# A change to a kernel

A Trainium2 kernel in raw Bass. Each change is traced through the code before it is run; then its result is given, and at the end why.

## The inputs

From the reference program:

~~~python
D_MODEL = 1024
BATCH = 1
SEQ = 512
DEPTH = 1
HEAD_DIM = 64
MOBA_HEADS = 8
MOBA_BLOCK = 256
MOBA_TOPK = 3
SWA_Q_HEADS = 8
SWA_KV_HEADS = 2
SWA_WINDOW = 128
N_REL_BUCKETS = 32
REL_MAX_DISTANCE = 2048
D_FF = 4 * D_MODEL
Q_CHUNK = 128
NORM_EPS = 1e-6
MOBA_WIDTH = MOBA_HEADS * HEAD_DIM
SWA_Q_WIDTH = SWA_Q_HEADS * HEAD_DIM
SWA_KV_WIDTH = SWA_KV_HEADS * HEAD_DIM
N_ATTN_HEADS = MOBA_HEADS + SWA_Q_HEADS
IN_WIDTH = 3 * MOBA_WIDTH + SWA_Q_WIDTH + 2 * SWA_KV_WIDTH + 2 * D_MODEL
kernel_name = "hybrid_moba_swa_gated_block"
_drawn_inputs = setup_inputs
def setup_inputs(seed: int = 0) -> dict:
    key = jax.random.key(seed)
    ks = jax.random.split(key, 20)
    f32 = jnp.float32
    nrm = lambda k, shape, s: jax.random.normal(k, shape, f32) * s
    return {
        "x": nrm(ks[0], (BATCH, SEQ, D_MODEL), 1.0),
        "rel_bias": nrm(ks[1], (N_REL_BUCKETS, N_ATTN_HEADS), 0.5),
        "g_mix": 1.0 + nrm(ks[2], (DEPTH, D_MODEL), 0.02),
        "w_in": nrm(ks[3], (DEPTH, D_MODEL, IN_WIDTH), D_MODEL ** -0.5),
        "b_gate": nrm(ks[4], (DEPTH, 2 * D_MODEL), 0.02),
        "q_norm_a": 1.0 + nrm(ks[5], (DEPTH, HEAD_DIM), 0.02),
        "k_norm_a": 1.0 + nrm(ks[6], (DEPTH, HEAD_DIM), 0.02),
        "q_norm_b": 1.0 + nrm(ks[7], (DEPTH, HEAD_DIM), 0.02),
        "k_norm_b": 1.0 + nrm(ks[8], (DEPTH, HEAD_DIM), 0.02),
        "sinks": nrm(ks[9], (DEPTH, SWA_Q_HEADS), 0.5),
        "w_branch_a": nrm(ks[10], (DEPTH, MOBA_WIDTH, D_MODEL), MOBA_WIDTH ** -0.5),
        "w_branch_b": nrm(ks[11], (DEPTH, SWA_Q_WIDTH, D_MODEL), SWA_Q_WIDTH ** -0.5),
        "w_out": nrm(ks[12], (DEPTH, D_MODEL, D_MODEL), D_MODEL ** -0.5),
        "g_ffn": 1.0 + nrm(ks[13], (DEPTH, D_MODEL), 0.02),
        "w_ff1": nrm(ks[14], (DEPTH, D_MODEL, D_FF), D_MODEL ** -0.5),
        "w_ff2": nrm(ks[15], (DEPTH, D_FF, D_MODEL), D_FF ** -0.5),
    }
def setup_inputs(seed=0):
    import zlib
    import numpy as np
    out = dict(_drawn_inputs(seed))
    spreads = {}
    factors = {'g_mix': 8.0,
     'b_gate': 8.0,
     'q_norm_a': 8.0,
     'k_norm_a': 8.0,
     'q_norm_b': 8.0,
     'k_norm_b': 8.0,
     'sinks': 29.841,
     'g_ffn': 8.669}
    for name, (base, spread) in spreads.items():
        noise = np.random.default_rng([zlib.crc32(name.encode()), seed]).standard_normal(out[name].shape)
        drawn = base * np.exp(spread * noise) if base else spread * noise
        out[name] = __import__('jax').numpy.asarray(drawn.astype(out[name].dtype))
    for name, factor in factors.items():
        out[name] = (out[name] * factor).astype(out[name].dtype)
    return out
~~~

## The kernel

This version passes the check below. Parts that the changes do not touch are left out, as marked.

~~~python
import numpy as np
import concourse.bass as bass
from concourse import mybir
from contextlib import ExitStack
D, S, HD, DFF = 1024, 512, 64, 4096
P = 128
KT = D // P
QT = S // P
NBUCKET, MAXDIST, WINDOW = 32, 2048, 128
# ... lines 10 to 16 stand in the diff
G_OUT = G_BRANCH + N_BRANCH
G_FF = G_OUT + N_OUT
CHUNKS = 4
PER_CHUNK = 16
N_SLABS = G_FF + CHUNKS * PER_CHUNK
LATE = G_BRANCH + 2
LOOP_FROM = LATE + 2
RAW, WS = 4, 2
# ... lines 25 to 39 stand in the diff
    ctx = ExitStack()
    with ctx:
        def sb(name, shape, dt):
            return ctx.enter_context(nc.sbuf_tensor(name, shape, dt))
        def sem(name):
            return ctx.enter_context(nc.semaphore(name))
        w_raw = sb("w_raw", [P, RAW, D], F32)
        w_hi, w_lo = sb("w_hi", [P, WS, D], R), sb("w_lo", [P, WS, D], R)
        x_hi, x_lo = sb("x_hi", [P, KT, S], R), sb("x_lo", [P, KT, S], R)
        qk_hi, qk_lo = sb("qk_hi", [P, 13, S], R), sb("qk_lo", [P, 13, S], R)
        v_parts = sb("v_parts", [P, 5, QT, 4, HD], R)
        store = sb("store", [P, 16, S], F32)
        pt_hi, pt_lo = sb("pt_hi", [P, QT, S], R), sb("pt_lo", [P, QT, S], R)
        y_both = sb("y_both", [P, S], F32)
        probs = sb("probs", [P, 4, S], F32)
        bias_m = sb("bias_m", [P, 4, S], F32)
        r_all = sb("r_all", [P, S], F32)
        ident = sb("ident", [P, P], F32)
        ones = sb("ones", [P, 1], F32)
        head_ones = pt_lo[:, 1, 0:P]
        par = sb("par", [P, N_PAR], F32)
        softmax = sb("softmax", [P, 3, 8], F32)
        neg, den, rec = (softmax[:, j, :] for j in range(3))
        bank = [ctx.enter_context(nc.psum_tensor(f"bank{i}", [P, 512], F32)) for i in range(8)]
        xsq = [store[:, j, :] for j in (8, 9, 10, 11)]
# ... lines 65 to 73 stand in the diff
        tabw = probs[0:NBUCKET + 1, 2, 0:NH]
        tmp_a, tmp_b = probs[:, 0, :], probs[:, 1, :]
        arrived = [sem(f"slab_arrived{i}") for i in range(RAW)]
        x_arrived = [sem(f"x_arrived{i}") for i in range(KT)]
        par_arrived = sem("par_arrived")
        tab_arrived = sem("tab_arrived")
# ... lines 80 to 82 left out
        const_ready, ident_ready = sem("const_ready"), sem("ident_ready")
        par_ready = sem("par_ready")
        w_hi_ready, w_lo_ready = sem("w_hi_ready"), sem("w_lo_ready")
        slab_done = sem("slab_done")
# ... lines 87 to 92 left out
        ms_done, ms_ready, r_root_ready, r_ready = (sem(n) for n in ("ms_done", "ms_ready", "r_root_ready", "r_ready"))
        tab_done, tab_copied = sem("tab_done"), sem("tab_copied")
        pre_ready, pre_v_ready = sem("pre_ready"), sem("pre_v_ready")
        sq_ready, ss_done, ss_read = sem("sq_ready"), sem("ss_done"), sem("ss_read")
        sq_lo_ready = sem("sq_lo_ready")
        root_ready, fix_ready = sem("root_ready"), sem("fix_ready")
        qk_hi_ready, qk_lo_ready = sem("qk_hi_ready"), sem("qk_lo_ready")
        vt_done, v_hi_ready, v_lo_ready = sem("vt_done"), sem("v_hi_ready"), sem("v_lo_ready")
# ... lines 101 to 109 left out
        x2_arrived = [sem(f"x2_arrived{i}") for i in range(KT)]
# ... lines 111 to 117 left out
        def qk_count(slab):
            return sum(kind != "v" for kind in QKV_KIND[:slab])
        def v_count(slab):
            return sum(kind == "v" for kind in QKV_KIND[:slab])
# ... lines 122 to 128 stand in the diff
        HEADS = [slice(0, HD), slice(HD, P)]
        def units(step):
            p, qt = step // QT, QT - 1 - step % QT
            return [(2 * step + e, 2 * p + e, e, qt) for e in range(2)]
# ... lines 133 to 138 left out
        def branch_banks(n):
            return (bank[3], bank[1]) if n % 2 else (bank[0], bank[4])
# ... lines 141 to 147 left out
        def _(sp):
# ... lines 149 to 159 left out
            def load_rest(g):
                sp.dma_start(w_raw[:, g, FIRST * P:D], slabs[g][:, FIRST * P:D]).then_inc(arrived[g], 16)
            def load_bias(i):
# ... lines 163 to 166 left out
                at, n = (T_B, 2 * P) if i < 8 else (T_A, S)
                src = bass.AP(tensor=tab_dram.tensor, offset=i * N_TAB + at, ap=[[1, P], [1, n]])
                sp.dma_start(bias_m[:, i % 4, 0:n], src).then_inc(bias_arrived[i % 4], 16)
            sp.dma_start(par[:, :], params).then_inc(par_arrived, 16)
            for k in range(KT):
                sp.dma_start(store[:, k, :], x_t[k]).then_inc(x_arrived[k], 16)
                if k == 0:
                    load_first(0)
                if k == 1:
                    load_rest(0)
            load_first(1)
            load_rest(1)
# ... lines 179 to 188 stand in the diff
                    load_bias(g - G_GATE - 3)
                    load_bias(g - G_GATE - 2)
                if G_BRANCH + 6 <= g < G_OUT + 6:
                    n = g - G_BRANCH - 6
                    sp.wait_ge(acc_read, read(G_BRANCH + n))
                    sp.dma_start(store[:, n, :], x_t[n]).then_inc(x2_arrived[n], 16)
# ... lines 195 to 202 left out
            for n in range(KT - 1):
                sp.wait_ge(out_ready, n + 1)
                sp.dma_start(out[n], store[:, 8 + n, :]).then_inc(out_stored, 16)
            for h, part in enumerate(HALF_TOKENS):
                sp.wait_ge(out_ready, KT + h)
                sp.dma_start(out[KT - 1][:, part], store[:, 8 + KT - 1, part]).then_inc(out_stored, 16)
            sp.wait_ge(out_stored, 16 * (KT + 1))
        @block.gpsimd
        def _(pool):
# ... lines 212 to 215 left out
            def split_lo(g, count):
                pool.wait_ge(w_hi_ready, count)
                pool.tensor_tensor(w_lo[:, g % WS, :], w_raw[:, g % RAW, :],
                                   w_hi[:, g % WS, :].bitcast(F32), ALU.subtract).then_inc(w_lo_ready, 1)
            for g in range(2):
                pool.wait_ge(w_hi_ready, 2 * g + 2)
                for k in range(FIRST, KT, FIRST):
                    part = slice(P * k, P * (k + FIRST))
                    pool.tensor_tensor(w_lo[:, g, part], w_raw[:, g, part], w_hi[:, g, part].bitcast(F32),
                                       ALU.subtract).then_inc(w_lo_ready if g and k + FIRST == KT else rest_ready, 1)
            def qk_split_lo(g):
                t, n = QKV_TILE[g], qk_count(g)
                pool.wait_ge(qk_hi_ready, n + 1)
                pool.tensor_tensor(qk_lo[:, t, :], pre[n % 2], qk_hi[:, t, :].bitcast(F32),
                                   ALU.subtract).then_inc(qk_lo_ready, 1)
            def normalise(step):
                for u, i, e, qt in units(step):
                    n = P * key_tiles(i, qt)[1]
                    pool.wait_ge(rec_ready, step + 1)
                    pool.tensor_scalar(probs[:, u % 4, 0:n], probs[:, u % 4, 0:n], rec[:, u % 8:u % 8 + 1], 1.0,
                                       ALU.mult, ALU.mult).then_inc(probs_ready, 1)
            def y_lo(p):
                pool.wait_ge(y_hi_ready, p + 1)
                pool.tensor_tensor(qk_lo[:, y_tile(p), :], y_both[:, :], qk_hi[:, y_tile(p), :].bitcast(F32),
# ... lines 240 to 248 stand in the diff
                if step >= 3 and step % 2:
                    s = G_GATE + 2 + (step - 3) // 2
                    split_lo(s, s + 3)
                if step >= 8 and step % 4 == 0:
# ... lines 253 to 259 left out
        def _(act):
            def split_hi(g, c=None):
                at = 0 if c is None else c * PER_CHUNK
                act.wait_ge(arrived[g % RAW], 16 * (g // RAW + 1) + (0 if c is None else c * (16 * PER_CHUNK // RAW)))
                if g >= WS:
                    act.wait_ge(slab_done, at + (g - WS + 1))
                act.activation(w_hi[:, g % WS, :], w_raw[:, g % RAW, :], ACT.Copy).then_inc(w_hi_ready, 1)
            def hi_part(g, part, loaded):
                act.wait_ge(loaded, 16)
                act.activation(w_hi[:, g, part], w_raw[:, g, part], ACT.Copy).then_inc(w_hi_ready, 1)
            act.preload_act_table_set("natural_log_exp_and_others")
            act.wait_ge(par_arrived, 16)
            for k in range(KT):
                if k == 1:
                    hi_part(0, slice(0, FIRST * P), first_arrived[0])
                if k == 2:
                    hi_part(0, slice(FIRST * P, D), arrived[0])
                act.wait_ge(x_arrived[k], 16)
                act.activation(x_hi[:, k, :], store[:, k, :], ACT.Copy,
                               scale=par[:, C_MIX + k:C_MIX + k + 1]).then_inc(x_hi_ready, 1)
            hi_part(1, slice(0, FIRST * P), first_arrived[1])
            hi_part(1, slice(FIRST * P, D), arrived[1])
            for k in range(KT):
                if k == 3:
                    split_hi(2)
                if k > 4:
# ... lines 286 to 299 stand in the diff
                act.activation(out_, out_, ACT.Exp, scale=-0.5).then_inc(ready, 1)
# ... lines 301 to 352 stand in the diff
                    if i < 8:
                        if u >= 4:
                            act.wait_ge(pt_done, u - 3)
                        act.activation(probs[:, u % 4, n:n + 1], par[:, C_SINK + i:C_SINK + i + 1],
                                       ACT.Copy).then_inc(sink_ready, 1)
# ... lines 358 to 363 left out
            def probs_t_hi(step):
                for u, i, e, qt in units(step):
                    nk = key_tiles(i, qt)[1]
                    act.wait_ge(pt_done, u + 1)
                    act.activation(pt_hi[:, u % 4, 0:P * nk], bank[5 + e][:, 0:P * nk], ACT.Copy).then_inc(pt_hi_ready, 1)
            def gate(n):
                for j in (n, 8 + n):
                    act.wait_ge(acc_read, read(G_GATE + j))
                    act.activation(store[:, j, :], store[:, j, :], ACT.Sigmoid,
                                   bias=par[:, C_BGATE + j:C_BGATE + j + 1]).then_inc(gate_ready, 1)
            def y_parts(p):
                for i in (2 * p, 2 * p + 1):
# ... lines 376 to 378 left out
                    act.activation(y_part(i), y_bank(i % 2)[HD:P, :], ACT.Copy).then_inc(y_part_ready, 1)
            def y_hi(p):
                act.wait_ge(y_sum_ready, 2 * p + 2)
                act.activation(qk_hi[:, y_tile(p), :], y_both[:, :], ACT.Copy).then_inc(y_hi_ready, 1)
            act.wait_ge(par_ready, 3)
# ... lines 384 to 390 stand in the diff
                    split_hi(G_GATE + 2 + (step - 2) // 2)
                if step >= 6 and step % 4 == 2:
                    y_parts(step // 4 - 1)
                if step >= 6 and step % 4 == 3:
                    y_hi(step // 4 - 1)
                if 0 < step < STEPS:
# ... lines 397 to 399 left out
            y_parts(NH // 2 - 1)
            y_hi(NH // 2 - 1)
            for n in range(N_BRANCH):
# ... lines 403 to 406 left out
                act.activation(x_hi[:, n, :], tmp_a, ACT.Copy).then_inc(m_hi_ready, 1)
            for n in range(N_OUT):
                act.wait_ge(acc_read, read(G_OUT + n))
                act.activation(qk_hi[:, n, :], store[:, n, :], ACT.Copy,
                               scale=par[:, C_FFN + n:C_FFN + n + 1]).then_inc(x1_hi_ready, 1)
# ... lines 412 to 414 left out
                act.activation((tmp_a, tmp_b)[n % 2] if n else r_all[:, :], store[:, n, :],
                               ACT.Square).then_inc(x1sq_ready, 1)
            def up(j, c, last=False):
                g = G_FF + j
                at = c * PER_CHUNK
                act.wait_ge(slab_done, at + (g + 1))
                act.activation(tmp_a, bank[g % 2][:, :], ACT.Relu).then_inc(relu_ready, 1)
# ... lines 422 to 426 left out
                act.activation(x_hi[:, j, :], tmp_b, ACT.Copy).then_inc(u_hi_ready, 1)
# ... lines 428 to 438 left out
        def _(dve):
            dve.memset(ones[:, :], 1.0 / D).then_inc(const_ready, 1)
# ... lines 441 to 444 left out
            last.then_inc(const_ready, 1)
            dve.memset(tabw[NBUCKET:NBUCKET + 1, :], MASK).then_inc(const_ready, 1)
            dve.wait_ge(par_arrived, 16)
            for a in (1, 3):
                col = par[:, C_NORM + a:C_NORM + a + 1]
                dve.tensor_scalar(col, col, HD ** -0.5, None, ALU.mult).then_inc(par_ready, 1)
            sinks = par[:, C_SINK:C_SINK + 8]
            dve.tensor_scalar(sinks, sinks, -1.0, None, ALU.mult).then_inc(par_ready, 1)
            def split_first(g):
                part = slice(0, FIRST * P)
                dve.wait_ge(w_hi_ready, 2 * g + 1)
                dve.tensor_tensor(w_lo[:, g, part], w_raw[:, g, part], w_hi[:, g, part].bitcast(F32),
                                  ALU.subtract).then_inc(first_ready, 1)
            for k in range(KT):
# ... lines 459 to 461 left out
                dve.scalar_tensor_tensor(out=x_lo[:, k, :], in0=store[:, k, :],
                                         scalar=par[:, C_MIX + k:C_MIX + k + 1],
                                         in1=x_hi[:, k, :].bitcast(F32), op0=ALU.mult,
                                         op1=ALU.subtract).then_inc(x_lo_ready, 1)
            split_first(1)
            for k in range(1, KT):
# ... lines 468 to 470 left out
                dve.tensor_tensor(x_sum, x_sum, xsq[k % 4], ALU.add).then_inc(xsum_ready, 1)
            def refine(out_, root_, square, x, ready, count):
                dve.scalar_tensor_tensor(out=out_, in0=square, scalar=-0.5, in1=x, op0=ALU.mult,
                                         op1=ALU.mult).then_inc(ready, 1)
                dve.wait_ge(ready, count - 1)
# ... lines 476 to 553 stand in the diff
                if qt == QT - 1:
                    dve.wait_ge(bias_arrived[i % 4], 16 * (i // 4 + 1))
                if u >= 4:
                    dve.wait_ge(pt_done, u - 3)
                dve.tensor_tensor_reduce(
                    out=probs[:, u % 4, 0:n], in0=bank[3 + e][:, 0:n], in1=bias_m[:, i % 4, 0:n],
                    scale=-1.0, scalar=par[:, C_SINK + i:C_SINK + i + 1] if i < 8 else 3e38,
                    op0=ALU.add, op1=ALU.min, accum_out=neg[:, u % 8:u % 8 + 1]).then_inc(max_ready, 1)
# ... lines 562 to 565 left out
            def probs_t_lo(u, i, e, qt):
                n = P * key_tiles(i, qt)[1]
                dve.wait_ge(pt_hi_ready, u + 1)
                dve.tensor_tensor(pt_lo[:, u % 4, 0:n], bank[5 + e][:, 0:n], pt_hi[:, u % 4, 0:n].bitcast(F32),
                                  ALU.subtract).then_inc(pt_lo_ready, 1)
            def gate_scale(j):
                dve.wait_ge(slab_done, G_GATE + j + 1)
                dve.tensor_tensor(store[:, j, :], bank[j % 2][:, :], r_all[:, :],
                                  ALU.mult).then_inc(acc_read, 1)
            def y_sums(p):
                for i in (2 * p, 2 * p + 1):
# ... lines 577 to 579 left out
                    dve.tensor_tensor(y_both[HEADS[i % 2], :], y_bank(i % 2)[0:HD, :], y_part(i),
                                      ALU.add).then_inc(y_sum_ready, 1)
            def y_lo(p):
                dve.wait_ge(y_hi_ready, p + 1)
                dve.tensor_tensor(qk_lo[:, y_tile(p), :], y_both[:, :], qk_hi[:, y_tile(p), :].bitcast(F32),
                                  ALU.subtract).then_inc(y_lo_ready, 1)
            dve.wait_ge(par_ready, 3)
# ... lines 587 to 602 left out
            for n in range(N_BRANCH):
                g = G_BRANCH + n
                dve.wait_ge(slab_done, g + 1)
# ... lines 606 to 608 left out
                dve.tensor_tensor(tmp_a, branch_banks(n)[1][:, :], store[:, n, :],
                                  ALU.mult).then_inc(part_ready, 1)
                dve.tensor_tensor(tmp_b, branch_banks(n)[0][:, :], store[:, 8 + n, :],
                                  ALU.mult).then_inc(acc_read, 1)
                if g + 2 == LATE:
                    dve.wait_ge(w_hi_ready, LATE + 3)
                    dve.wait_ge(w_lo_ready, LATE - 1)
                    dve.tensor_tensor(w_lo[:, LATE % WS, :], w_raw[:, LATE % RAW, :],
                                      w_hi[:, LATE % WS, :].bitcast(F32), ALU.subtract).then_inc(w_lo_ready, 1)
                dve.wait_ge(part_ready, n + 1)
                dve.wait_ge(acc_read, read(g))
                dve.tensor_tensor(tmp_a, tmp_a, tmp_b, ALU.add).then_inc(m_ready, 1)
                dve.wait_ge(m_hi_ready, n + 1)
                dve.tensor_tensor(x_lo[:, n, :], tmp_a, x_hi[:, n, :].bitcast(F32),
                                  ALU.subtract).then_inc(m_lo_ready, 1)
            for n in range(N_OUT):
                g = G_OUT + n
                dve.wait_ge(slab_done, g + 1)
                dve.wait_ge(x2_arrived[n], 16)
                dve.tensor_tensor(store[:, n, :], bank[5 + n % 2][:, :], store[:, n, :],
                                  ALU.add).then_inc(acc_read, 1)
                dve.memset(store[:, 8 + n, :], 0.0)
                dve.wait_ge(x1_hi_ready, n + 1)
                dve.scalar_tensor_tensor(out=qk_lo[:, n, :], in0=store[:, n, :],
                                         scalar=par[:, C_FFN + n:C_FFN + n + 1],
                                         in1=qk_hi[:, n, :].bitcast(F32), op0=ALU.mult,
                                         op1=ALU.subtract).then_inc(x1_lo_ready, 1)
                if n:
# ... lines 637 to 639 left out
                    dve.tensor_tensor(r_all[:, :], r_all[:, :], (tmp_a, tmp_b)[n % 2],
                                      ALU.add).then_inc(x1sum_ready, 1)
            def up(j, c):
# ... lines 643 to 646 left out
                dve.tensor_tensor(tmp_b, tmp_a, tmp_a, ALU.mult).then_inc(acc_read, 1)
                dve.wait_ge(u_hi_ready, c * 8 + (j + 1))
                dve.tensor_tensor(x_lo[:, j, :], tmp_b, x_hi[:, j, :].bitcast(F32),
                                  ALU.subtract).then_inc(u_lo_ready, 1)
            with dve.Fori(0, CHUNKS - 1) as c:
                for j in range(8):
                    up(j, c)
                for n in range(8):
                    g = G_FF + 8 + n
                    dve.wait_ge(slab_done, c * PER_CHUNK + (g + 1))
                    dve.tensor_tensor(store[:, 8 + n, :], bank[g % 2][:, :], store[:, 8 + n, :],
                                      ALU.add).then_inc(acc_read, 1)
            dve.wait_ge(ms2_done, 1)
            dve.tensor_scalar(r_all[:, :], bank[6][:, :], EPS, None, ALU.add).then_inc(ms2_ready, 1)
            dve.wait_ge(ms2_ready, 1)
            dve.reciprocal(r_all[:, :], r_all[:, :]).then_inc(r2_ready, 1)
            for j in range(8):
                up(j, CHUNKS - 1)
            for n in range(8):
# ... lines 666 to 668 left out
                dve.tensor_tensor(o, o, r_all[:, :], ALU.mult).then_inc(scaled_ready, 1)
                dve.wait_ge(scaled_ready, n + 1)
                dve.tensor_tensor(o, o, store[:, n, :], ALU.add).then_inc(rest_sum_ready, 1)
                dve.wait_ge(rest_sum_ready, n + 1)
                for h, part in enumerate(HALF_TOKENS if n == 7 else [slice(0, S)]):
                    if n < 7 or h:
                        dve.wait_ge(slab_done, g + 1)
# ... lines 676 to 679 left out
                    dve.tensor_tensor(tmp_a[:, part], bank[2 if h else g % 2][:, part], r_all[:, part],
                                      ALU.mult).then_inc(acc_read, 1)
                    dve.wait_ge(acc_read, read(g) + h)
                    dve.tensor_tensor(o[:, part], tmp_a[:, part], o[:, part], ALU.add).then_inc(out_ready, 1)
        @block.tensor
        def _(pe):
# ... lines 686 to 693 left out
            def weight(g, kt):
                c = slice(P * kt, P * kt + P)
                return w_hi[:, g % WS, c], w_lo[:, g % WS, c]
            def slab_part(g, acc, moving, kts, start=True, stop=True):
                return products(acc[:, :], [weight(g, kt) + moving(kt) for kt in kts], start, stop)
            def from_x(kt):
                return x_hi[:, kt, :], x_lo[:, kt, :]
            def from_qk(kt):
                return qk_hi[:, kt, :], qk_lo[:, kt, :]
            def head_norm_sum(g):
                n = qk_count(g)
                pe.wait_ge(sq_lo_ready, n + 1)
# ... lines 706 to 730 stand in the diff
            for _ in range(WARM_UP):
# ... lines 732 to 747 stand in the diff
                            pe.wait_ge(first_ready, g + 1)
                        elif g and kt >= KT - FIRST:
                            pe.wait_ge(w_lo_ready, 1)
                        else:
                            pe.wait_ge(rest_ready, N_REST * g + kt // FIRST)
# ... lines 753 to 773 stand in the diff
                    pe.wait_ge(max_ready, 2 * step)
                for a in range(3):
                    for u, i, e, qt in units(step):
                        k0, nk = key_tiles(i, qt)
                        q = (qk_lo if a == 1 else qk_hi)[HEADS[e], q_tile(i), P * qt:P * qt + P]
                        k = (qk_lo if a == 2 else qk_hi)[HEADS[e], k_tile(i), P * k0:P * (k0 + nk)]
                        last = pe.matmul(bank[3 + e][:, 0:P * nk], q, k, start=(a == 0), stop=(a == 2))
# ... lines 781 to 791 left out
            def values(step):
                for u, i, e, qt in units(step):
# ... lines 794 to 799 left out
                    for j in range(nk):
# ... lines 801 to 804 left out
                        last = pe.matmul(y_bank(e)[0:HD, qs], v_parts[:, v, k0 + j, 2 * e, :], pt_lo[:, u % 4, part],
# ... lines 806 to 808 left out
            def gate_part(j, kts, stop):
                g = G_GATE + j
                if kts[0] == 0:
                    pe.wait_ge(w_lo_ready, g)
                    if j < 2:
                        qkv_read(g - 3)
                    else:
                        pe.wait_ge(acc_read, read(g - 2))
# ... lines 817 to 824 stand in the diff
                kts = [0, 1, 2, 3] if step % 2 == 0 else [4, 5, 6, 7]
                gate_part(step // 2, kts, step % 2 == 1)
# ... lines 827 to 834 stand in the diff
                if kts[0] == 0:
                    pe.wait_ge(w_lo_ready, g)
                    if n == 0:
                        pe.wait_ge(acc_read, read(g - 2))
                    elif n == 1:
                        pe.wait_ge(max_ready, 2 * STEPS)
                    else:
                        pe.wait_ge(acc_read, read(g - 2))
                slab_part(g, branch_banks(n)[0], lambda kt: from_qk(Y_B + kt), kts, kts[0] == 0, kts[-1] == 3)
            def branch_a(n, kts):
                last = slab_part(G_BRANCH + n, branch_banks(n)[1], lambda kt: from_qk(Y_A + kt - 4), kts,
                                 kts[0] == 4, kts[-1] == 7)
                if kts[-1] == 7:
                    last.then_inc(slab_done, 1)
# ... lines 849 to 852 left out
            pe.wait_ge(max_ready, 2 * STEPS)
            pe.wait_ge(y_lo_ready, NH // 2 - 1)
# ... lines 855 to 859 left out
            pe.wait_ge(y_lo_ready, NH // 2)
# ... lines 861 to 865 left out
            for n in range(N_OUT):
# ... lines 867 to 870 left out
                for kt in range(KT):
                    if n == 0:
                        pe.wait_ge(m_lo_ready, kt + 1)
                    last = slab_part(g, bank[5 + n % 2], from_x, [kt], kt == 0, kt == KT - 1)
                last.then_inc(slab_done, 1)
            def feed_forward(c, last_chunk=False):
                at = c * PER_CHUNK
                for j in range(8):
# ... lines 879 to 881 left out
                    for kt in range(KT):
                        if j == 0:
                            pe.wait_ge(x1_lo_ready, kt + 1)
                        last = slab_part(g, bank[g % 2], from_qk, [kt], kt == 0, kt == KT - 1)
                    last.then_inc(slab_done, 1)
                for n in range(8):
# ... lines 888 to 896 left out
                    for kt in range(KT):
                        if n == 0:
                            pe.wait_ge(u_lo_ready, c * 8 + (kt + 1))
                        last = slab_part(g, bank[g % 2], from_x, [kt], kt == 0, kt == KT - 1)
                    last.then_inc(slab_done, 1)
# ... lines 902 to 904 left out
            mean_square(r_all[:, :], bank[6]).then_inc(ms2_done, 1)
# ... lines 906 to 913 left out
def distance_onehot():
    hot = np.zeros((NBUCKET + 1, N_TAB), np.float32)
# ... lines 916 to 920 left out
def as_slabs(w):
    n = w.shape[1] // P
    return w.reshape(KT, P, n, P).transpose(2, 1, 0, 3).reshape(n, P, D)
def kernel(**inputs):
    import concourse.bacc as bacc
    from concourse.bass_utils import run_bass_kernel_spmd
    a = {k: np.asarray(v) for k, v in inputs.items()}
    order_b = [t + 4 * e for t in range(4) for e in range(2)]
    w_in = a["w_in"][0]
    wa = 8 * HD
    at = np.cumsum([0, wa, wa, wa, wa, 2 * HD, 2 * HD, D])
    qa, ka, va, qb, kb, vb, ga, gb = (w_in[:, i:j] for i, j in zip(at, [*at[1:], w_in.shape[1]]))
# ... lines 933 to 939 stand in the diff
    ff2 = np.stack([as_slabs(w) for w in a["w_ff2"][0].reshape(CHUNKS, D, D)])
    slabs = np.concatenate([as_slabs(w_qkv), as_slabs(w_branch), as_slabs(a["w_out"][0]),
                            np.concatenate([ff1, ff2], axis=1).reshape(CHUNKS * PER_CHUNK, P, D)])
    def columns(v):
        return v.reshape(-1, P).T
    def twice(v):
        return np.tile(v.reshape(-1, 1), (2, 1))
    params = np.concatenate(
        [columns(a["g_mix"]), columns(a["g_ffn"]), columns(a["b_gate"]), twice(a["k_norm_b"]),
         twice(a["q_norm_b"]), twice(a["k_norm_a"]), twice(a["q_norm_a"]),
         np.tile(a["sinks"].reshape(1, 8)[:, order_b], (P, 1))], axis=1)
# ... lines 951 to 964 left out
~~~

## The check

Each version is built for the chip and then run in the instruction-level simulator with its race detector on. The run must end, and the outputs must be finite and agree with the reference within bounds. A version can fail by a data race, a semaphore race, a deadlock, NaN or inf, wrong values, a read of memory that it has not written, or a refusal by the build. The simulator fills memory that was never written with NaN and refuses most reads of bytes that still belong to an earlier tile. The race detector takes semaphore waits and drains, with what follows from them, as order. Queue order serves between TensorE's matmuls and transposes, except in the row-tile case below; on another engine it does not order a compute instruction's write after an earlier compute instruction's read, whatever the distance. It also counts as data races, when nothing orders them, two engines on one PSUM bank and 32-partition quadrant, reads included; two matmuls from different row tiles of one tiling mode into one bank and quadrant; and two Pool instructions in which different Q7 cores both read or both write the same 16 partitions, the cores being counted from each operand's start partition. A wait on an engine's compute instruction covers its earlier compute instructions. Most reads of SBUF or PSUM bytes last written under another tensor's name are refused, padding included.

## Change 1, to the kernel above

~~~diff
--- before.py
+++ after.py
@@ -10,7 +10,6 @@
 EPS = 1e-6
 MASK = -1e30
 NH = 16
-KV_B, V_B = 0, 5
 N_QKV, N_GATE, N_BRANCH, N_OUT = 18, 16, 8, 8
 G_GATE = N_QKV
 G_BRANCH = G_GATE + N_GATE
@@ -25,15 +24,15 @@
 FIRST = 2
 N_REST = KT // FIRST - 1
 WARM_UP = 10
-QKV_KIND = ["k", "q", "q", "q", "q", "v"] + ["k", "q"] * 4 + ["v"] * 4
-QKV_TILE = [0, 1, 2, 3, 4, 0] + [5, 9, 6, 10, 7, 11, 8, 12] + [1, 2, 3, 4]
-K_SLAB = {t: g for g, t in enumerate(QKV_TILE) if QKV_KIND[g] == "k"}
+QKV_KIND = ["k", "q", "q", "v", "q", "v", "q", "v"] + ["k", "q"] * 4 + ["v"] * 2
+QKV_TILE = [0, 1, 2, 0, 3, 1, 4, 2] + [5, 9, 6, 10, 7, 11, 8, 12] + [3, 4]
+FIRST_A = 8
 Y_B, Y_A = 1, 9
 C_MIX, C_FFN, C_BGATE, C_NORM, C_SINK, N_PAR = 0, 8, 16, 32, 36, 44
 T_A, T_B, N_TAB = 0, 640, 1024
 STEPS = 4 * NH // 2
 def norm_column(slab):
-    return C_NORM + (0 if slab < V_B else 2) + (QKV_KIND[slab] == "q")
+    return C_NORM + (0 if slab < FIRST_A else 2) + (QKV_KIND[slab] == "q")
 def build(nc, x_t, slabs, params, table, onehot, tab_dram, out):
     F32, R = mybir.dt.float32, mybir.dt.float32r
     ALU, ACT = mybir.AluOpType, mybir.ActivationFunctionType
@@ -65,9 +64,11 @@
         x_sum = store[:, 12, :]
         r_inv_sq = store[:, 11, :]
         r_root, r_root_sq = store[:, 6, :], store[:, 10, :]
-        sq, mean_sq, root, root_sq, fix = (store[:, j, :] for j in (14, 15, 8, 7, 9))
+        sq, mean_sq = [store[:, j, :] for j in (14, 3)], [store[:, j, :] for j in (15, 0)]
+        root, root_sq = [store[:, j, :] for j in (8, 1)], [store[:, j, :] for j in (7, 2)]
+        fix = store[:, 9, :]
         pre = [store[:, 13, :], store[:, 5, :]]
-        sq_hi, sq_lo = pt_hi[:, 0, :], pt_lo[:, 0, :]
+        sq_hi, sq_lo = [pt_hi[:, j, :] for j in (0, 1)], [pt_lo[:, j, :] for j in (0, 2)]
         pre_v = store[:, 10, :]
         tab = bias_m[0:NH, 0:2, :].rearrange("p a n -> p (a n)")
         hot = probs[0:NBUCKET + 1, 0:2, :].rearrange("p a n -> p (a n)")
@@ -122,7 +123,9 @@
         def read(g):
             return g - N_QKV + 1
         def acc(g):
-            return bank[{3: 5, 4: 6, 5: 7}.get(g, g % 3)]
+            return bank[(0, 1, 2, 6, 7)[g % 5]]
+        def is_v(g):
+            return QKV_KIND[g] == "v"
         N_QK, N_V = qk_count(N_QKV), v_count(N_QKV)
         def key_tiles(i, qt):
             return QT - 1 - qt, min(2, qt + 1) if i < 8 else qt + 1
@@ -179,10 +182,10 @@
             sp.dma_start(hot, onehot).then_inc(tab_arrived, 16)
             sp.dma_start(tabw[0:NBUCKET, :], table).then_inc(tab_arrived, 16)
             for g in range(2, G_FF):
-                if g == 14:
+                if g == 16:
                     sp.wait_ge(tab_copied, 2)
                     sp.dma_start(tab_dram, tab).then_inc(tab_stored, 16)
-                if g == 16:
+                if g == 17:
                     for i in range(4):
                         load_bias(i)
                 if g >= G_GATE + 7 and (g - G_GATE - 3) % 2 == 0 and g - G_GATE - 3 < NH:
@@ -240,9 +243,9 @@
                                    ALU.subtract).then_inc(y_lo_ready, 1)
             for s in range(2, G_GATE + 2):
                 split_lo(s, s + 3)
-                g = s - 4 if s <= V_B + 3 else s - 3
-                if 0 <= g < N_QKV and QKV_KIND[g] != "v":
-                    qk_split_lo(g)
+                for g in {5: (0, 1), 6: (2,)}.get(s, (s - 4,) if s > 6 else ()):
+                    if not is_v(g):
+                        qk_split_lo(g)
             for step in range(STEPS + 1):
                 if step >= 1:
                     normalise(step - 1)
@@ -286,14 +289,12 @@
                     act.wait_ge(xsum_ready, k - 4)
                 act.activation(xsq[k % 4] if k else x_sum, store[:, k, :], ACT.Square).then_inc(xsq_ready, 1)
             def qkv_square(g):
-                if QKV_KIND[g] != "v":
-                    n = qk_count(g)
-                    act.wait_ge(slab_done, g + 1)
-                    if n:
-                        act.wait_ge(sq_lo_ready, n)
-                        act.wait_ge(ss_done, n)
-                    act.activation(sq_hi, acc(g)[:, :], ACT.Square).then_inc(sq_ready, 1)
-                    act.activation(sq, acc(g)[:, :], ACT.Square).then_inc(sq_ready, 1)
+                n = qk_count(g)
+                act.wait_ge(slab_done, g + 1)
+                if n >= 2:
+                    act.wait_ge(ss_done, n - 1)
+                act.activation(sq_hi[n % 2], acc(g)[:, :], ACT.Square).then_inc(sq_ready, 1)
+                act.activation(sq[n % 2], acc(g)[:, :], ACT.Square).then_inc(sq_ready, 1)
             def power(out_, square, in_, ready, count):
                 act.activation(out_, in_, ACT.Ln).then_inc(ready, 1)
                 act.wait_ge(ready, count - 2)
@@ -301,52 +302,44 @@
                 act.wait_ge(ready, count - 1)
                 act.activation(square, out_, ACT.Square).then_inc(ready, 1)
             def qkv_hi(g):
-                t = QKV_TILE[g]
-                if QKV_KIND[g] != "v":
-                    act.wait_ge(pre_ready, qk_count(g) + 1)
-                    n = qk_count(g) % 2
-                    act.activation(qk_hi[:, t, :], pre[n], ACT.Copy).then_inc(qk_hi_ready, 1)
-                else:
-                    act.wait_ge(vt_done, v_count(g) + 1)
-                    act.activation(v_parts[:, t, :, 0::2, :],
-                                   bank[5][:, :].rearrange("p (t e d) -> p t e d", t=QT, e=2),
-                                   ACT.Copy).then_inc(v_hi_ready, 1)
+                n, t = qk_count(g), QKV_TILE[g]
+                act.wait_ge(pre_ready, n + 1)
+                act.activation(qk_hi[:, t, :], pre[n % 2], ACT.Copy).then_inc(qk_hi_ready, 1)
+            def v_hi(g):
+                act.wait_ge(vt_done, v_count(g) + 1)
+                act.activation(v_parts[:, QKV_TILE[g], :, 0::2, :],
+                               bank[5][:, :].rearrange("p (t e d) -> p t e d", t=QT, e=2),
+                               ACT.Copy).then_inc(v_hi_ready, 1)
             def qkv_root(g):
-                if QKV_KIND[g] != "v":
-                    n = qk_count(g)
-                    act.wait_ge(ss_read, n + 1)
-                    if n:
-                        act.wait_ge(fix_ready, 2 * n)
-                    power(root, root_sq, mean_sq, root_ready, 3 * n + 3)
-            for g in range(N_QKV):
-                if g and QKV_KIND[g - 1] == "v":
-                    qkv_hi(g - 1)
-                if g == 1:
-                    split_hi(3)
+                n = qk_count(g)
+                act.wait_ge(ss_read, n + 1)
+                if n >= 2:
+                    act.wait_ge(fix_ready, 2 * (n - 1))
+                power(root[n % 2], root_sq[n % 2], mean_sq[n % 2], root_ready, 3 * n + 3)
+            split_hi(3)
+            qkv_square(0)
+            qkv_square(1)
+            for g in range(2, N_QKV):
+                split_hi(g + 2)
+                if not is_v(g):
+                    qkv_square(g)
                 if g == 2:
-                    qkv_square(3)
-                elif g not in (3, 4, 7):
-                    qkv_square(g)
-                if g in (2, 3, 5):
-                    split_hi(g + 3)
+                    qkv_root(0)
+                    qkv_root(1)
                 if g == 3:
-                    qkv_square(4)
-                if g > 6:
-                    split_hi(g + 2)
-                if g == 1:
-                    qkv_root(0)
-                    split_hi(4)
-                    qkv_square(2)
-                if g == 4:
+                    qkv_hi(0)
+                    qkv_hi(1)
+                if g >= 4 and not is_v(g - 2):
+                    qkv_hi(g - 2)
+                if g >= 6 and is_v(g - 1):
+                    v_hi(g - 1)
+                if g == 5:
+                    v_hi(3)
+                if g >= 3 and not is_v(g - 1):
+                    qkv_root(g - 1)
+                if g == 3:
                     act.wait_ge(ms_ready, 1)
                     power(r_root, r_root_sq, r_inv_sq, r_root_ready, 3)
-                    split_hi(7)
-                if g and QKV_KIND[g - 1] != "v":
-                    qkv_hi(g - 1)
-                if g == 6:
-                    qkv_square(7)
-                if g:
-                    qkv_root(g)
             def exps(step):
                 for u, i, e, qt in units(step):
                     n = P * key_tiles(i, qt)[1]
@@ -384,7 +377,7 @@
             for step in range(STEPS + 2):
                 if step == 0:
                     exps(0)
-                    qkv_hi(N_QKV - 1)
+                    v_hi(N_QKV - 1)
                 if step >= 2:
                     probs_t_hi(step - 2)
                 if step >= 2 and step % 2 == 0:
@@ -476,78 +469,81 @@
                 dve.scalar_tensor_tensor(out=out_, in0=out_, scalar=1.5, in1=root_, op0=ALU.add,
                                          op1=ALU.mult).then_inc(ready, 1)
             def qk_split_squares(g):
-                if QKV_KIND[g] != "v":
-                    n = qk_count(g)
-                    dve.wait_ge(sq_ready, 2 * n + 2)
-                    if n:
-                        dve.wait_ge(ss_done, n)
-                    dve.tensor_tensor(sq_lo, sq, sq_hi.bitcast(F32), ALU.subtract).then_inc(sq_lo_ready, 1)
+                n = qk_count(g)
+                dve.wait_ge(sq_ready, 2 * n + 2)
+                if n >= 2:
+                    dve.wait_ge(ss_done, n - 1)
+                dve.tensor_tensor(sq_lo[n % 2], sq[n % 2], sq_hi[n % 2].bitcast(F32),
+                                  ALU.subtract).then_inc(sq_lo_ready, 1)
+            def x_mean_square():
+                dve.wait_ge(ms_done, 1)
+                dve.tensor_scalar(r_inv_sq, bank[5][:, :], EPS, None, ALU.add).then_inc(ms_ready, 1)
+                dve.wait_ge(ms_ready, 1)
             def qk_mean(g):
-                if QKV_KIND[g] != "v":
-                    n = qk_count(g)
-                    dve.wait_ge(ss_done, n + 1)
-                    if n == 0:
-                        dve.wait_ge(ms_done, 1)
-                        dve.tensor_scalar(r_inv_sq, bank[6][:, :], EPS, None, ALU.add).then_inc(ms_ready, 1)
-                        dve.wait_ge(ms_ready, 1)
-                    else:
-                        dve.wait_ge(fix_ready, 2 * n)
-                    dve.scalar_tensor_tensor(out=mean_sq, in0=r_inv_sq, scalar=EPS, in1=bank[3 + n % 2][:, :],
-                                             op0=ALU.mult, op1=ALU.add).then_inc(ss_read, 1)
-            def qk_refine(g):
-                if QKV_KIND[g] != "v":
-                    n = qk_count(g)
-                    dve.wait_ge(root_ready, 3 * n + 3)
-                    if n:
-                        dve.wait_ge(pre_ready, n)
-                    refine(fix, root, root_sq, mean_sq, fix_ready, 2 * n + 2)
+                n = qk_count(g)
+                dve.wait_ge(ss_done, n + 1)
+                if n >= 2:
+                    dve.wait_ge(fix_ready, 2 * (n - 1))
+                dve.scalar_tensor_tensor(out=mean_sq[n % 2], in0=r_inv_sq, scalar=EPS, in1=bank[3 + n % 2][:, :],
+                                         op0=ALU.mult, op1=ALU.add).then_inc(ss_read, 1)
             def qk_norm(g):
-                if QKV_KIND[g] != "v":
-                    n = qk_count(g)
-                    dve.wait_ge(fix_ready, 2 * n + 2)
-                    if n >= 2:
-                        dve.wait_ge(qk_lo_ready, n - 1)
-                    dve.wait_ge(par_ready, 2)
-                    c = norm_column(g)
-                    to = pre[n % 2][:, ::-1] if QKV_KIND[g] == "k" else pre[n % 2]
-                    dve.scalar_tensor_tensor(out=to, in0=acc(g)[:, :], scalar=par[:, c:c + 1],
-                                             in1=fix, op0=ALU.mult, op1=ALU.mult).then_inc(pre_ready, 1)
+                n = qk_count(g)
+                dve.wait_ge(root_ready, 3 * n + 3)
+                if n:
+                    dve.wait_ge(pre_ready, n)
+                refine(fix, root[n % 2], root_sq[n % 2], mean_sq[n % 2], fix_ready, 2 * n + 2)
+                dve.wait_ge(fix_ready, 2 * n + 2)
+                if n >= 2:
+                    dve.wait_ge(qk_lo_ready, n - 1)
+                dve.wait_ge(par_ready, 2)
+                c = norm_column(g)
+                to = pre[n % 2][:, ::-1] if QKV_KIND[g] == "k" else pre[n % 2]
+                dve.scalar_tensor_tensor(out=to, in0=acc(g)[:, :], scalar=par[:, c:c + 1],
+                                         in1=fix, op0=ALU.mult, op1=ALU.mult).then_inc(pre_ready, 1)
             def v_scale(g):
-                if QKV_KIND[g] == "v":
-                    n = v_count(g)
-                    dve.wait_ge(slab_done, g + 1)
-                    dve.wait_ge(r_ready, 2)
-                    if n:
-                        dve.wait_ge(v_lo_ready, n)
-                    dve.tensor_tensor(pre_v[:, ::-1], acc(g)[:, :], r_all[:, :], ALU.mult).then_inc(pre_v_ready, 1)
+                n = v_count(g)
+                dve.wait_ge(slab_done, g + 1)
+                dve.wait_ge(r_ready, 2)
+                if n:
+                    dve.wait_ge(vt_done, n)
+                dve.tensor_tensor(pre_v[:, ::-1], acc(g)[:, :], r_all[:, :], ALU.mult).then_inc(pre_v_ready, 1)
             def v_split_lo(g):
-                if QKV_KIND[g] == "v":
-                    t = QKV_TILE[g]
-                    dve.wait_ge(v_hi_ready, v_count(g) + 1)
-                    dve.tensor_tensor(v_parts[:, t, :, 1::2, :],
-                                      bank[5][:, :].rearrange("p (t e d) -> p t e d", t=QT, e=2),
-                                      v_parts[:, t, :, 0::2, :].bitcast(F32),
-                                      ALU.subtract).then_inc(v_lo_ready, 1)
-            for g in range(N_QKV):
-                if g and QKV_KIND[g - 1] == "v":
-                    v_split_lo(g - 1)
-                v_scale(g)
-                early = g <= 4 or g == 7
-                if not early:
-                    qk_refine(g - 1)
-                qk_split_squares(g)
-                if g and early:
-                    qk_refine(g - 1)
-                if g:
-                    qk_norm(g - 1)
-                qk_mean(g)
-                if g == V_B - 1:
+                t = QKV_TILE[g]
+                dve.wait_ge(v_hi_ready, v_count(g) + 1)
+                dve.tensor_tensor(v_parts[:, t, :, 1::2, :],
+                                  bank[5][:, :].rearrange("p (t e d) -> p t e d", t=QT, e=2),
+                                  v_parts[:, t, :, 0::2, :].bitcast(F32),
+                                  ALU.subtract).then_inc(v_lo_ready, 1)
+            def table_half(h):
+                dve.wait_ge(tab_done, h + 1)
+                dve.tensor_copy(tab[:, S * h:S * h + S], bank[5][0:NH, :]).then_inc(tab_copied, 1)
+            qk_split_squares(0)
+            qk_split_squares(1)
+            x_mean_square()
+            qk_mean(0)
+            qk_mean(1)
+            for g in range(2, N_QKV):
+                if g in (10, 11):
+                    table_half(g - 10)
+                if g == 4:
                     dve.wait_ge(r_root_ready, 3)
                     refine(r_all[:, :], r_root, r_root_sq, r_inv_sq, r_ready, 2)
-                if g == 9:
-                    dve.wait_ge(tab_done, 1)
-                    dve.tensor_copy(tab[:, 0:S], bank[7][0:NH, :]).then_inc(tab_copied, 1)
-                    dve.tensor_copy(tab[:, S:N_TAB], bank[6][0:NH, :]).then_inc(tab_copied, 1)
+                    v_scale(3)
+                if not is_v(g):
+                    qk_split_squares(g)
+                elif g > 3:
+                    v_scale(g)
+                if g == 2:
+                    qk_norm(0)
+                    qk_norm(1)
+                if g == 5:
+                    v_split_lo(3)
+                if g >= 6 and is_v(g - 1):
+                    v_split_lo(g - 1)
+                if g >= 3 and not is_v(g - 1):
+                    qk_norm(g - 1)
+                if not is_v(g):
+                    qk_mean(g)
             def scores_max(u, i, e, qt):
                 n = P * key_tiles(i, qt)[1]
                 dve.wait_ge(scores_done, u + 1)
@@ -706,25 +702,35 @@
                 if n >= 2:
                     pe.wait_ge(ss_read, n - 1)
                 o = bank[3 + n % 2][:, :]
-                pe.matmul(o, head_ones, sq_hi, start=True, stop=False)
-                pe.matmul(o, head_ones, sq_lo, start=False, stop=True).then_inc(ss_done, 1)
+                pe.matmul(o, head_ones, sq_hi[n % 2], start=True, stop=False)
+                pe.matmul(o, head_ones, sq_lo[n % 2], start=False, stop=True).then_inc(ss_done, 1)
             def v_transpose(g):
                 pe.wait_ge(pre_v_ready, v_count(g) + 1)
                 if v_count(g):
                     pe.wait_ge(v_lo_ready, v_count(g))
+                else:
+                    pe.wait_ge(ms_ready, 1)
                 for t in range(QT):
                     last = pe.transpose(bank[5][:, P * t:P * t + P], pre_v[:, P * t:P * t + P], ident[:, :])
                 last.then_inc(vt_done, 1)
             def after(g):
-                if QKV_KIND[g] == "v":
+                if is_v(g):
                     v_transpose(g)
                 else:
                     head_norm_sum(g)
             def qkv_read(g):
-                if QKV_KIND[g] == "v":
+                if is_v(g):
                     pe.wait_ge(pre_v_ready, v_count(g) + 1)
                 else:
                     pe.wait_ge(pre_ready, qk_count(g) + 1)
+            def table_product(h):
+                if h:
+                    pe.wait_ge(tab_copied, 1)
+                else:
+                    pe.wait_ge(tab_arrived, 32)
+                    pe.wait_ge(const_ready, 3)
+                    pe.wait_ge(v_lo_ready, v_count(8))
+                pe.matmul(bank[5][0:NH, :], tabw, hot[:, S * h:S * h + S], start=True, stop=True).then_inc(tab_done, 1)
             def mean_square(total, out_):
                 return pe.matmul(out_[:, :], ones[:, :].to_broadcast([P, P]), total, start=True, stop=True)
             pe.wait_ge(const_ready, 1)
@@ -732,16 +738,13 @@
                 pe.matmul(bank[7][:, 0:P], ones[:, :].to_broadcast([P, P]), ones[:, :].to_broadcast([P, P]), start=True, stop=True)
             pe.wait_ge(const_ready, 3)
             pe.wait_ge(ident_ready, 2)
-            AFTER = {2: 7, 3: 6, 4: 5, 5: 6, 6: 7, 7: 7, 8: 5, 9: 4, 10: 4, 11: 4, 12: 4, 13: 4, 14: 4}
+            AFTER = {(3, 0): 0, (3, 2): 1, (3, 6): 2, (5, 4): 3, (5, 5): 4}
+            AFTER.update({(g, 5): g - 1 for g in range(6, N_QKV)})
             for g in range(N_QKV):
                 if g > 1:
                     pe.wait_ge(w_lo_ready, g)
-                if g > 8:
-                    qkv_read(g - 3)
-                elif g > 5:
-                    qkv_read(g - 6)
-                if g == 4:
-                    pe.wait_ge(ms_ready, 1)
+                if g >= 5:
+                    qkv_read(g - 5)
                 for kt in range(KT):
                     if g < 2:
                         if kt < FIRST:
@@ -753,21 +756,15 @@
                     if g == 0:
                         pe.wait_ge(x_lo_ready, kt + 1)
                     last = slab_part(g, acc(g), from_x, [kt], kt == 0, kt == KT - 1)
-                    if g == 2 and kt == 2:
+                    if (g, kt) == (2, KT - 1):
                         pe.wait_ge(xsum_ready, KT - 1)
-                        mean_square(x_sum, bank[6]).then_inc(ms_done, 1)
-                        after(0)
-                    if g == 8 and kt == 6:
-                        pe.wait_ge(tab_arrived, 32)
-                        qkv_read(4)
-                        qkv_read(5)
-                        pe.matmul(bank[7][0:NH, :], tabw, hot[:, 0:S], start=True, stop=True)
-                        pe.matmul(bank[6][0:NH, :], tabw, hot[:, S:N_TAB], start=True,
-                                  stop=True).then_inc(tab_done, 1)
-                    if g == V_B + 1 and kt == 5:
-                        qkv_read(3)
-                    if g >= 2 and kt == AFTER.get(g, 3 if QKV_KIND[g - 1] != "v" else 5):
-                        after(g - 1)
+                        mean_square(x_sum, bank[5]).then_inc(ms_done, 1)
+                    if (g, kt) in AFTER:
+                        if AFTER[g, kt] == N_QKV - 2:
+                            pe.wait_ge(tab_copied, 2)
+                        after(AFTER[g, kt])
+                    if (g, kt) in ((10, 2), (11, 2)):
+                        table_product(g - 10)
                 last.then_inc(slab_done, 1)
             def scores(step):
                 if step:
@@ -817,8 +814,15 @@
                 last = slab_part(g, bank[j % 2], from_x, kts, kts[0] == 0, stop)
                 if stop:
                     last.then_inc(slab_done, 1)
-            pe.wait_ge(qk_lo_ready, N_QK)
+            pe.wait_ge(qk_lo_ready, qk_count(FIRST_A))
+            pe.wait_ge(ss_read, N_QK)
             for step in range(STEPS):
+                if step == 2:
+                    pe.wait_ge(pre_ready, N_QK)
+                    pe.wait_ge(pre_v_ready, N_V)
+                    pe.wait_ge(v_lo_ready, N_V)
+                if step == STEPS // 2:
+                    pe.wait_ge(qk_lo_ready, N_QK)
                 if step >= 2:
                     probs_transpose(step - 2)
                 scores(step)
@@ -827,8 +831,6 @@
                 if step == 0:
                     after(N_QKV - 1)
                 if step >= 2:
-                    if step == 2:
-                        pe.wait_ge(v_lo_ready, N_V)
                     values(step - 2)
             def branch_b(n, kts=(0, 1, 2, 3)):
                 g = G_BRANCH + n
@@ -933,7 +935,9 @@
     qb = qb.reshape(D, 8, HD)[:, order_b].reshape(D, wa)
     ka, qa = ka.reshape(D, 4, P), qa.reshape(D, 4, P)
     kq = [t[:, p] for p in range(4) for t in (ka, qa)]
-    w_qkv = np.concatenate([kb, qb, vb, *kq, va, ga, gb], axis=1)
+    qb, va = qb.reshape(D, 4, P), va.reshape(D, 4, P)
+    w_qkv = np.concatenate([kb, qb[:, 0], qb[:, 1], vb, qb[:, 2], va[:, 0], qb[:, 3], va[:, 1], *kq,
+                            va[:, 2], va[:, 3], ga, gb], axis=1)
     branch_b = a["w_branch_b"][0].reshape(8, HD, D)[order_b].reshape(wa, D)
     w_branch = np.concatenate([branch_b, a["w_branch_a"][0]], axis=0)
     ff1 = as_slabs(a["w_ff1"][0]).reshape(CHUNKS, 8, P, D)
~~~

### Trace

**1. Hunks in order.**
- Constants: 18 qkv slabs reordered. k/q are 0,1,2,4,6,8..15; v are 3,5,7,16,17. `K_SLAB`, `V_B`, `KV_B` go.
- Buffers: `sq`, `mean_sq`, `root`, `root_sq`, `sq_hi`, `sq_lo` become pairs in store 14/3, 15/0, 8/1, 7/2, pt_hi 0/1, pt_lo 0/2.
- `acc(g)` cycles banks 0,1,2,6,7.
- SP: table store moves to g=16, bias loads to g=17.
- Pool: the `qk_split_lo` schedule.
- ACT and DVE: loops rewritten, `v_hi` split off, table copied in halves.
- PE: `AFTER` keyed by (g, kt); x mean square, v transposes and table all in bank 5; `qkv_read(g - 5)`; late waits spread over steps 0, 2 and 16.
- Host: `w_qkv` column order.

**2. Layout against order.** The host gives kb, qb0, qb1, vb, qb2, va0, qb3, va1, four k/q pairs, va2, va3. Tiles `[0,1,2,0,3,1,4,2]`, then 5,9,6,10,..., then `[3,4]`, match them: vb in v tile 0, va in 1..4. `norm_column` splits at 8, where the first A key stands. qk_count is 0,1,2,3,3,4,4,5,5,6,...,13; N_QK=13, N_V=5. No printed line outside the diff uses a removed name; the omitted lines cannot be checked.

**3. Do new scratch slots overwrite x?** `sq[1]` is store 3, written by ACT in `qkv_square(1)`. ACT itself read store 3 for its square, and its queue alone does not order that write. At k=7 ACT waits `xsum_ready` 3. The add behind that count consumes `xsq[3]`; its own wait is among omitted lines, but a correct add needs square 3. DVE's x_lo read is covered by `slab_done`, since slab 0 waited `x_lo_ready` 8. Stores 0, 1, 2 follow the same chain. Stores 7 and 5 are written only after `ms_done`, which stands behind `xsum_ready` 7 and hence square 7. `r_root_sq` and `pre_v` share store 10: `v_scale(3)` waits `r_ready` 2, after refine has read the root square.

**4. Pair reuse.** At n=2 ACT waits `ss_done` 1. PE posts that after reading pair 0 and after waiting `sq_lo_ready` 1, so DVE's read is covered too. DVE's `sq_lo` write has the same wait. `mean_sq` and `root` at n wait `fix_ready` 2(n-1), exactly the end of refine n-2; for n=12 that is 22. `fix` is single, and refine n waits `pre_ready` n. `pre` waits `qk_lo_ready` n-1, behind the ACT copy and the Pool read of n-2. `head_ones` is pt_lo slot 1, untouched by slots 0/2.

**5. Accumulator banks.** Slab 5 reuses bank 0 and waits `pre_ready` 1. Slab 8 reuses bank 6 and waits `pre_v_ready` 1. Slab 17 reuses bank 2 after slab 12. The ACT squares precede roots, so DVE's norm is the last reader. Gate slab 18 uses bank 0, whose last user is slab 15: `qkv_read(g - 3)` names 15. Gate 19 uses bank 1 and names 16. Both agree.

**6. Bank 5.** The x mean is written after slab 2 kt 7; the first v transpose waits `ms_ready` 1. Later transposes wait `v_lo_ready`, after both ACT and DVE reads. `table_product(0)` at (10,2) waits `v_lo_ready` 3, covering v slabs 3,5,7. Product 1 waits `tab_copied` 1. Slab 16's transpose at (17,5) waits `tab_copied` 2. `pre_v` reuse now waits `vt_done` n rather than `v_lo_ready`; the PE transpose is its reader, so that count closes it.

**7. Start-up deadlock?** ACT: split 3, squares 0 and 1, split 4 (`slab_done` 3), square 2, roots 0 and 1. PE in slab 3: after(0) at kt 0, after(1) at kt 2, after(2) at kt 6. after(2) needs `ss_read` 1 and `sq_lo_ready` 3. DVE does mean 0, mean 1, then split 2, which needs square 2 and `ss_done` 1. Mean 1 needs only kt 2. Norms 0 and 1 precede mean 2, but PE does not need them before slab 5. Progress holds. ACT g=3 does split 5 after `slab_done` 4, copies 0 and 1, root 2, then the r power. DVE norm(2) needs `qk_lo_ready` 1; Pool at s=5 needs split 5 and copy 0, both ahead of root 2.

**8. V start.** (5,4) needs `pre_v_ready` 1: DVE at g=4 waits `r_root_ready` 3, from ACT g=3. (5,5) needs square 4, issued by ACT after `slab_done` 5. (6,5) needs `v_lo_ready` 1: ACT g=5 `v_hi(3)`, then DVE g=5. Nothing there needs slab 6 finished.

**9. Middle and last trips.** At g=10 DVE enters `table_half(0)` after mean(9), `ss_done` 7, from (10,5). PE posts `tab_done` at (10,2), and (11,2) can then pass. Norm(9) needs `qk_lo_ready` 5, Pool at s=10, whose split was issued at ACT g=8. Norm(15) needs count 11, slab 13, Pool s=17, split at ACT g=15. At g=17 ACT waits `slab_done` 18, copies 15 and does `v_hi(16)`; PE's (17,5) transpose needed only `v_scale(16)` from DVE g=16. Pool finishes slab 15 at s=19, giving 13. SP's g=16 wait for `tab_copied` 2 needs only slabs up to 11.

**10. Weaker waits before attention.** Steps 0 to 15 read B tiles 0..4, covered by `qk_lo_ready` 5; `ss_read` 13 frees banks 3 and 4. A heads start at step 16, where count 13 is awaited. Step 2 frees banks 5, 6 and the accumulators through `pre_ready`, `pre_v_ready` and `v_lo_ready`. Could `gate_scale(5)` overwrite `pre[1]` while Pool reads it? Pool's reads precede its `normalise(0)`. Transposing probabilities needs that result, and gate slab 5 ends many steps later; the transpose's wait is omitted from view.

**11. Is the step 2 wait circular?** It now stands before `probs_transpose(0)`. `v_hi(17)` needs after(17), at PE step 0, and `exps(0)`, so only step 0 scores. The DVE place of `v_split_lo(17)` is among omitted lines. The old kernel wrote bank 5 in `probs_transpose(0)` with no printed v wait ahead, so either an omitted wait there or an earlier DVE position ordered it. Both let the new wait complete.

**12. Weighing.** No printed line yields a race, cycle or wrong tile. The riskiest access is ACT's write of store 3 over x, closed by `act.wait_ge(xsum_ready, k - 4)`. The remaining risk lies in omitted callers and the DVE attention loop. The forecast is a pass.

Verdict before the run: it passes the check (chance of passing: 83 in 100).

### Result

The version passed the check. It also gave the right result on a Trainium2 chip.

## Why change 1 passed

A near version deadlocked:

~~~text
DeadlockException: Deadlock detected!
simulate(): machine quiescent with 40 timeline(s) still parked — deadlock:
  core 0 I-1914: parked on SemWait { wait: SyncWait { sync_type: semaphore, id: 144, ant_name: Some("ss_done"), wait_mode: sem_ge_imm, wait_value: Some(8), wait_reg: None }, receive_overhead_ns: 11 }
  core 0 I-3248: parked on SemWait { wait: SyncWait { sync_type: semaphore, id: 140, ant_name: Some("tab_copied"), wait_mode: sem_ge_imm, wait_value: Some(1), wait_reg: None }, receive_overhead_ns: 29 }
[cut]
~~~

From that version to this one:

~~~diff
--- before.py
+++ after.py
@@ -524,4 +524,6 @@
             qk_mean(1)
             for g in range(2, N_QKV):
+                if g in (10, 11):
+                    table_half(g - 10)
                 if g == 4:
                     dve.wait_ge(r_root_ready, 3)
@@ -543,6 +545,4 @@
                 if not is_v(g):
                     qk_mean(g)
-                if g in (10, 11):
-                    table_half(g - 10)
             def scores_max(u, i, e, qt):
                 n = P * key_tiles(i, qt)[1]
~~~

The easiest place to break was the half-table handshake on bank 5. PE issues `table_product(0)` at (10, 2) and `after(9)` at (10, 5). It then reaches `table_product(1)` at (11, 2), which holds at `pe.wait_ge(tab_copied, 1)`. Here DVE runs `if g in (10, 11): table_half(g - 10)` at the head of its trip. Before `table_half(0)` its latest mean is `qk_mean(9)`: count 6, so `ss_done` 7, posted at (10, 5). The copy therefore needs no count that PE posts behind its wait at (11, 2).

The near version put the same call after `qk_mean(g)`. At g = 10, `qk_count(10)` is 7, so `dve.wait_ge(ss_done, n + 1)` asks for 8. The eighth `ss_done` comes from `after(10)` at (11, 5), behind PE's wait at (11, 2). DVE then waits for PE and PE for DVE.

The message shows both waits: I-1914 on `ss_done` 8, likely `qk_mean(10)`, and I-3248 on `tab_copied` 1, likely `table_product(1)`. The deciding rule comes from the code and message: each engine passes its own waits in program order, so a count posted behind a parked wait cannot arrive before that wait is met, and never arrives if meeting the wait depends on that count.

The trace in hindsight. The forecast was right. Step 9 decided it: it put `table_half(0)` after mean(9) with `ss_done` 7 from (10, 5), and product 0 at (10, 2). Recounting gives the same values. It did not work out what one mean later would do: `ss_done` 8, from (11, 5). Step 12 named a different access, store 3, as the riskiest.

Step 3 rested on an unseen wait before the `x_sum` add. Step 10 left the probability transpose's wait unseen, and step 11 guessed that either ordering of `v_split_lo(17)` works. The check settles these three for the simulator. The correct chip run shows no hang or wrong result there, though it does not by itself prove ordering.

To carry over. When a copy that frees a PSUM bank moves within another engine's loop, list the waits ahead of it and find where the tensor queue posts each count. None may be posted behind the tensor wait that this copy must satisfy.
